# A change to a kernel

A Trainium2 kernel in raw Bass. Each change is traced through the code before it is run; then its result is given, and at the end why.

## The inputs

From the reference program:

~~~python
D_MODEL = 1024
BATCH = 1
SEQ = 1024
DEPTH = 2
N_A = DEPTH // 2
N_B = DEPTH - N_A
RET_HEADS = 4
RET_QK_DIM = D_MODEL // RET_HEADS
RET_V_DIM = 2 * D_MODEL // RET_HEADS
RET_CHUNK = 128
ROPE_BASE = 10000.0
RET_IN_WIDTH = 2 * RET_HEADS * RET_QK_DIM + 2 * RET_HEADS * RET_V_DIM
FOX_HEADS = 16
FOX_HEAD_DIM = D_MODEL // FOX_HEADS
Q_BLOCK = 128
FORGET_BIAS_CENTER = 2.0
D_FF = 4 * D_MODEL
EPS = 1e-6
MAX_POS_OFFSET = 4096
kernel_name = "yoco_retention_forgetting_attention_adaln"
_drawn_inputs = setup_inputs
def setup_inputs(seed: int = 0) -> dict:
    key = jax.random.key(seed)
    ks = jax.random.split(key, 24)
    f32 = jnp.float32
    D = D_MODEL
    def w(k, shape, fan_in, s=1.0):
        return jax.random.normal(k, shape, f32) * (s * fan_in ** -0.5)
    def gain(k, shape):
        return 1.0 + 0.02 * jax.random.normal(k, shape, f32)
    x = jax.random.normal(ks[0], (BATCH, SEQ, D), f32)
    c = jax.random.normal(ks[1], (BATCH, D), f32)
    offset = jax.random.randint(ks[2], (BATCH, 1), 0, MAX_POS_OFFSET, dtype=jnp.int32)
    positions = offset + jnp.arange(SEQ, dtype=jnp.int32)[None, :]
    return {
        "x": x,
        "c": c,
        "positions": positions,
        "norm_mix_gain": gain(ks[3], (DEPTH, D)),
        "norm_mlp_gain": gain(ks[4], (DEPTH, D)),
        "w_ada": w(ks[5], (DEPTH, D, 6 * D), D, 0.5),
        "b_ada": 0.02 * jax.random.normal(ks[6], (DEPTH, 6 * D), f32),
        "w_mlp_in": w(ks[7], (DEPTH, D, D_FF), D),
        "w_mlp_out": w(ks[8], (DEPTH, D_FF, D), D_FF),
        "ret_w_in": w(ks[9], (N_A, D, RET_IN_WIDTH), D),
        "ret_norm_gain": gain(ks[10], (N_A, RET_HEADS, RET_V_DIM)),
        "ret_w_out": w(ks[11], (N_A, RET_HEADS * RET_V_DIM, D), RET_HEADS * RET_V_DIM),
        "kv_norm_gain": gain(ks[12], (D,)),
        "kv_w_ada": w(ks[13], (D, 2 * D), D, 0.5),
        "kv_b_ada": 0.02 * jax.random.normal(ks[14], (2 * D,), f32),
        "kv_w": w(ks[15], (D, 2 * D + FOX_HEADS), D),
        "forget_bias": FORGET_BIAS_CENTER + 0.1 * jax.random.normal(ks[16], (FOX_HEADS,), f32),
        "k_norm_gain": gain(ks[17], (FOX_HEAD_DIM,)),
        "fox_w_in": w(ks[18], (N_B, D, 2 * D), D),
        "q_norm_gain": gain(ks[19], (N_B, FOX_HEAD_DIM)),
        "fox_w_out": w(ks[20], (N_B, D, D), D),
    }
def setup_inputs(seed=0):
    import zlib
    import numpy as np
    out = dict(_drawn_inputs(seed))
    spreads = {}
    factors = {'norm_mix_gain': 7.494,
     'norm_mlp_gain': 4.746,
     'ret_norm_gain': 8.0,
     'kv_norm_gain': 31.413,
     'kv_b_ada': 8.0,
     'forget_bias': 8.0,
     'k_norm_gain': 32.922,
     'q_norm_gain': 32.906}
    for name, (base, spread) in spreads.items():
        noise = np.random.default_rng([zlib.crc32(name.encode()), seed]).standard_normal(out[name].shape)
        drawn = base * np.exp(spread * noise) if base else spread * noise
        out[name] = __import__('jax').numpy.asarray(drawn.astype(out[name].dtype))
    for name, factor in factors.items():
        out[name] = (out[name] * factor).astype(out[name].dtype)
    return out
~~~

## The kernel

This version passes the check below. Parts that the changes do not touch are left out, as marked.

~~~python
from contextlib import ExitStack
import numpy as np
import concourse.bass as bass
from concourse import mybir
ALU = mybir.AluOpType
ACT = mybir.ActivationFunctionType
AX = mybir.AxisListType
F32 = mybir.dt.float32
F32R = mybir.dt.float32r
BF16 = mybir.dt.bfloat16
I32 = mybir.dt.int32
P = 128
D = 1024
S = 1024
KT = D // P
HALF = 512
RET_HEADS = 4
RET_DK = D // RET_HEADS
RET_DV = 2 * D // RET_HEADS
# ... lines 20 to 24 left out
W_QK, W_V = 0, 8
# ... lines 26 to 31 left out
A_QK, A_V, A_MLP0 = 8, 24, 56
# ... lines 33 to 36 left out
Z_RET, Z_MLP0, Z_FOX, Z_MLP1 = 0, 32, 36, 52
ZR_MLP1 = 36
# ... lines 39 to 44 stand in the diff
    def add(self, ins):
        ins.then_inc(self.sem, 1)
# ... lines 47 to 50 left out
    def loop(self, i, per, ahead=0):
        self.start, self.per = self.n, per
        self.run = i * per + ahead * per
# ... lines 54 to 57 left out
def build(nc, x, vec_a, vec_b, forget_bias, positions, w_ada, kv_w_ada, w_mlp_in, w_mlp_out, ret_w_in,
          ret_w_out, kv_w, fox_w_in, fox_w_out, ret_decay, out):
    with ExitStack() as ctx:
        def sem(name):
            return ctx.enter_context(nc.semaphore(name))
        def sb(name, shape, dt=F32):
            return ctx.enter_context(nc.sbuf_tensor(name, shape, dt))
        def region(nbytes, *layouts):
            base, sets = nc.sbuf_base, []
            for layout in layouts:
                with ExitStack() as scope:
                    sets.append([scope.enter_context(nc.sbuf_tensor(n, s, d)) for n, s, d in layout])
# ... lines 70 to 101 left out
        (misc,), (sq_high,), (q1_first, k1_first) = region(
            20 * 1024, [("misc", [P, 5, S], F32)], [("sq_high", [P, 2, S], F32R)], [("q1_first", [P, S], F32R), ("k1_first", [P, S], F32R)])
# ... lines 104 to 111 left out
        ada = sb("ada", [P, 112])
        bias_a = sb("bias_a", [P, 112])
        vec = sb("vec", [P, 67])
        c_act = sb("c_act", [P, KT])
        lane_sum = sb("lane_sum", [P, P])
        ada_lanes = sb("ada_lanes", [P, 32])
        mod = sb("mod", [P, 5, KT])
# ... lines 119 to 128 left out
        wf_raw = low_tiles[:, 1, 2 * P:3 * P].rearrange("p (k n) -> p k n", n=FOX_HEADS)
        relu_out = low_tiles[:]
# ... lines 131 to 137 stand in the diff
        slabs = (slab_h[:], slab_m, slab_s, slab_t[:])
        y_ret = misc[:, 0:2, :].rearrange("p a (b n) -> p (a b) n", n=HALF)
        y_sq = misc[:, 2, :].rearrange("p (b n) -> p b n", n=HALF)
        z_ret = misc[:, 3, :].rearrange("p (b n) -> p b n", n=HALF)
        rstd_ret = misc[:, 4, 0:HALF]
        y_acc = misc[:, 4, HALF:S]
        probs = misc[:, 0:4, :].rearrange("p a (b n) -> p (a b) n", n=HALF)
        y_fox = misc[:, 4, :]
        fv_first = stage[:, 4, :].rearrange("p (b n) -> p b n", n=P)
        qk_hi = misc[:, 3:5, :].bitcast(F32R)
# ... lines 148 to 151 left out
        f_hi_row, f_lo_row, plus_row = (misc[0:FOX_HEADS, n, :] for n in (1, 0, 2))
# ... lines 153 to 157 left out
        ada_ps, ada_ps_v, ada_ps_g = bank[6], bank[0], bank[3]
# ... lines 159 to 168 left out
        def h_temp(b, pos):
# ... lines 170 to 174 left out
            return misc[:, 2 + pos % 4 // 2, half(pos % 2)]
# ... lines 176 to 185 left out
        x_s = scratch("x_s", (KT, P, S))
        gate_k_s, gate_q_s = scratch("gate_k_s", (FOX_HEADS, 6, S)), scratch("gate_q_s", (FOX_HEADS, 4, S))
        const_ready, mean_ready = sem("const_ready"), sem("mean_ready")
        small_loaded, pos_loaded = sem("small_loaded"), sem("pos_loaded")
        stage_dma = [sem(f"stage_dma{i}") for i in range(8)]
        w_loaded = [sem(f"w_loaded{i}") for i in range(2)]
# ... lines 192 to 198 stand in the diff
        d_full, d_free = sem("d_full"), sem("d_free")
        sq_ready, sq_used, stat_full = sem("sq_ready"), sem("sq_used"), sem("stat_full")
        var_ready, rstd_done = sem("var_ready"), sem("rstd_done")
        xn_ready, h_hi_done, h_lo_done = sem("xn_ready"), sem("h_hi_done"), sem("h_lo_done")
        dve_step = sem("dve_step")
        vec_ps, vec_sb, mod_done = sem("vec_ps"), sem("vec_sb"), sem("mod_done")
        ada_acc_done, ada_ps_done, ada_read = sem("ada_acc_done"), sem("ada_ps_done"), sem("ada_read")
        ada_turned = sem("ada_turned")
        angle_ready, c_trig_done = sem("angle_ready"), sem("c_trig_done")
        rot_done = sem("rot_done")
# ... lines 209 to 298 left out
        V_ORDER, FV_ORDER = (0, 1, 2, 3, 4, 5, 6, 7), (2, 3, 4, 5, 6, 7, 0, 1)
# ... lines 300 to 304 left out
        FIRST_SRC = (1, 2, 4, 1, 2, 4)
        ring_of, pieces_of, holder, src_of, src_holder = [], [], {}, [], {}
        for b, kh in enumerate(SLABS):
            for i in range(7):
                mine = []
                for part in range(kh // 2):
# ... lines 311 to 314 left out
                    src = FIRST_SRC[e] if e < len(FIRST_SRC) else e % 4
# ... lines 316 to 323 left out
        for n, (b, i) in enumerate(P_OF):
# ... lines 325 to 327 left out
            for m in range(4):
                for at in ADDS[i]:
                    before = tile_adds.get((at, m), 0)
                    n_add += 1
                    adds_of.setdefault((n, m), []).append((at, before, n_add))
                    tile_adds[at, m] = n_add
        N_MID, N_ADD = n_mid, n_add
        def ring_a(t, slot):
            if slot == RING_X:
                return xa_hi[:] if t is w_hi else xa_lo[:]
            return t[:, slot // 2, slot % 2 * S:slot % 2 * S + S]
        def ring_b(t, slot):
            if slot == RING_X:
                return xb_hi[:] if t is z_hi else xb_lo[:]
# ... lines 342 to 344 left out
        A11, A12, A21, A22, S1 = range(5)
        PROD_A = (A11, A12, A11, S1, A21, A12, A22)
# ... lines 347 to 352 stand in the diff
            return 7 * (PAIRS_BEFORE[ph] + q) + n
        def copied(ph, q, n):
# ... lines 355 to 359 left out
        def quarter(hf, kh):
            return (slice(None), slice(4 * kh, 4 * kh + 4), half(hf))
        def raw_part(q, m, first, count):
            return w_raw[:, q % 2, :].rearrange("p (k u n) -> p u k n", u=2, n=P)[:, m, first:first + count, :]
        def split_part(t, first, count, n=HALF):
            flat = t[:].rearrange("p a n -> p (a n)")[:, first * HALF:(first + count) * HALF]
            return flat.rearrange("p (k n) -> p k n", n=n)
        def sum_rows(first, count):
            return xT[:, 4 + first:4 + first + count, half(1)]
        def gate_sum_rows(first, count):
            return misc[:, 3:5, :].rearrange("p a (b n) -> p (a b) n", n=HALF)[:, first:first + count, :]
        def in_batch(q, b, rows=sum_rows):
            raw = (lambda: raw_part(q, 0, 0, 8), lambda: rows(0, 2), lambda: rows(2, 2),
                   lambda: raw_part(q, 1, 4, 4))[b]()
            first, count, n = ((0, 2, P), (2, 2, HALF), (4, 2, HALF), (6, 1, P))[b]
# ... lines 375 to 429 left out
        def _(sp):
# ... lines 431 to 433 left out
            def load_pair(p, slot, src, first=False):
                if not first:
                    sp.wait_ge(lo_done, p - 1)
                dst = w_raw[:, slot, :].rearrange("p (k m) -> p k m", k=src.shape[1])
                sp.dma_start(dst, src).then_inc(w_loaded[slot], 16)
            def in_pair(w, col):
                return in_w(w)[:, :, bass.ds(col, 256)]
            def out_pair(w, row, j):
                rows = w[bass.ds(row, 512), :].rearrange("(k p) n -> p k n", p=P)
# ... lines 443 to 455 stand in the diff
                        col = w * D + g * 256
                        sp.dma_start(slabs[g][:, w, 4 * x:4 * x + 4, :], in_w(w_ada[0])[:, 4 * x:4 * x + 4, col:col + 256])\
                          .then_inc(slab_loaded[g][x if g < 3 else 0], 16)
            sp.wait_ge(stage_dma[4], 16)
            sp.wait_ge(mean_ready, 1)
            load_pair(0, 0, in_pair(ret_w_in, 0), first=True)
# ... lines 462 to 466 left out
            sp.wait_ge(a_full, 7)
# ... lines 468 to 494 stand in the diff
                else:
                    sp.wait_ge(split_lo_done, in_split(0, q - 2, 3))
                dst = w_raw[:, q % 2, :].rearrange("p (k m) -> p k m", k=KT)
# ... lines 498 to 518 stand in the diff
                sp.dma_start(xT[quarter(n // 2, n % 2)], x_quarter(n // 2, n % 2)).then_inc(x_moved[n], 16)
            with sp.Fori(1, RET_HEADS) as h:
                for j in range(2):
                    load_pair(h * 2 + (W_RET + j), j, out_pair(ret_w_out, h * 512, j))
            def mlp_loads(base, layer, d_end):
                for j in range(2):
                    load_pair(base + j, j, in_pair(w_mlp_in[layer], 256 * j))
# ... lines 526 to 528 left out
                def load_in(q):
# ... lines 530 to 533 left out
                    dst = w_raw[:, q % 2, :].rearrange("p (k m) -> p k m", k=KT)
                    sp.dma_start(dst, in_pair(w_mlp_in[layer], 512 + 256 * q)).then_inc(in_loaded[q % 2], 16)
# ... lines 536 to 546 left out
                def load_a(b, n, parts=(0, 1)):
                    kh, mh, kp = SLABS[b], n // 2, n % 2
                    row, each = (0, 16)[b] * P, kh // 2
                    src = w_mlp_out[layer][row:row + 2 * kh * P, mh * HALF:mh * HALF + HALF]
                    src = src.rearrange("(k two p) n -> two p k n", two=2, p=P)[kp]
                    for x in parts:
                        dst = blk_a[n][:, x * each * HALF:(x + 1) * each * HALF].rearrange("p (k n) -> p k n", n=HALF)
                        sp.dma_start(dst, src[:, x * each:x * each + each, :]).then_inc(blk_a_loaded[n][x], 16)
# ... lines 555 to 601 left out
            for g in range(2):
                for j in range(2):
                    load_pair(g * 2 + (W_FOX + j), j, out_pair(fox_w_out, g * 512, j))
                for h in range(9) if g == 0 else range(9, FOX_HEADS):
                    if h == 0:
                        sp.wait_ge(h_part_free, 1)
                        for dst, src in head_parts(1)[:4]:
                            sp.dma_start(dst, src).then_inc(second_qk_loaded, 16)
# ... lines 610 to 619 left out
        def _(pool):
# ... lines 621 to 626 left out
            for m in (ident, ident_b):
                if m is ident_b:
                    for t in range(3, 8):
                        pool.dma_start(xin[t], x[t * P:(t + 1) * P, :]).then_inc(stage_dma[t], 16)
                    pool.dma_start(misc[:, 4, :].bitcast(I32), positions.partition_broadcast(P)).then_inc(pos_loaded, 16)
# ... lines 632 to 641 left out
            def spill_v(dst, unit, a_base, order):
                for n in range(4):
                    slot = T_SLOT + n % 2
                    wait_run(a_free, unit * 8 + (a_base + 2 * n + 2))
                    rows = dst[order[2 * n] * P:(order[2 * n] + 2) * P, bass.ds(unit * HALF, HALF)]
# ... lines 647 to 649 left out
            def sum_squares(a):
                for hf in range(2):
                    squares_before, sums_before = 16 * a - 8 + 8 * hf, 13 * (a - 1) + 7 * hf
                    for k in range(1, 8 - hf):
# ... lines 654 to 656 left out
                        before = squared[:, 0, half(hf)] if k == 1 else rstd[:, half(hf)]
# ... lines 658 to 665 left out
            pool.wait_ge(rot_done, 8)
            def load_decay(h, in_tile, q_tile, done):
                dec = ret_decay[bass.ds(h, 1)]
                for dst, src in ((in_tile[:, 0:P], dec[:, :, 0:P].rearrange("a p n -> p (a n)")),
                                 (in_tile[:, P:388], dec[:, :, 0:260].rearrange("a p n -> p (a n)")),
                                 (q_tile, dec[:, 0:1, 0:260].rearrange("a b n -> (a b n)").partition_broadcast(P))):
                    pool.dma_start(dst, src).then_inc(done, 16)
# ... lines 673 to 682 left out
            for dst, src, n in ((rk_first[:], qk_s[8:10, :, 0:HALF].rearrange("a p n -> p a n"), 3),
# ... lines 684 to 686 left out
                pool.dma_start(dst, src).then_inc(ret_first_loaded, 16)
            spill_gates(NG - 1)
            pool.wait_ge(in_full, full(0, NG, 0))
            def load_head(h):
                def tokens(src, first, hf):
                    return src[bass.ds(first, 2), :, hf * HALF:(hf + 1) * HALF].rearrange("a p n -> p a n")
                for hf in range(2):
# ... lines 694 to 698 left out
                    rows = v_s[cols, bass.ds(h * RET_DV, RET_DV)].rearrange("(b p) n -> p b n", p=P)
                    pool.dma_start(rv[:, 4 * hf:4 * hf + 4, :], rows).then_inc(ret_loaded[hf], 16)
# ... lines 701 to 704 left out
            for dst, src in ((rq[:, :, upper], qk_s[0:2, :, upper].rearrange("a p n -> p a n")),
                             (rk[:, :, upper], qk_s[8:10, :, upper].rearrange("a p n -> p a n")),
                             (rv[:, 4:8, :], v_s[upper, 0:RET_DV].rearrange("(b p) n -> p b n", p=P))):
                pool.dma_start(dst, src).then_inc(ret_second_loaded, 16)
# ... lines 709 to 716 left out
            def mlp(layer):
                def load_b(e):
                    n = prod_of[e]
                    b, i = P_OF[n]
                    src, before, _ = src_of[e]
                    first = (0, 8)[b] + 2 * pieces_of[n].index(e)
                    if before is not None:
                        pool.wait_ge(ring_b_lo, layer * NE + before + 1)
                    pool.dma_start(misc[:, src, :].rearrange("p (k n) -> p k n", n=HALF),
                                 t_s[i, first:first + 2].rearrange("k p n -> p k n")).then_inc(piece_b_loaded[src], 16)
# ... lines 727 to 770 left out
            def load_qk(h, done, first=0):
                for dst, src in head_parts(h)[first:]:
                    pool.dma_start(dst, src).then_inc(done, 16)
            def load_v(h):
# ... lines 775 to 777 left out
                pool.dma_start(dst[:, :, at:at + 64], rows).then_inc(done, 16)
# ... lines 779 to 817 left out
        def _(act):
            def log_and_exp():
                nc.scalar.preload_act_table_set("natural_log_exp_and_others")
            def prep(p, slot, first=False):
                act.wait_ge(w_loaded[slot], (p // 2) * 16 + 16 if isinstance(p, int) else p * 8 + (16 - 8 * slot))
# ... lines 823 to 831 left out
            def root(n, src, dst, scale):
                act.wait_ge(stat_full, n)
                nc.scalar.activation(dst, src, ACT.Ln, scale=scale, bias=EPS).then_inc(var_ready, 1)
# ... lines 835 to 838 left out
            def h_high(b, pos):
                hf, k = h_item(b, pos)
                act.wait_ge(xn_ready, 16 * b + pos + 1)
                nc.scalar.activation(h_hi[:, k, half(hf)], h_temp(b, pos), ACT.Identity,
                                     bias=ada[:, H_SHIFT[b] + k:H_SHIFT[b] + k + 1]).then_inc(h_hi_done, 1)
# ... lines 844 to 942 left out
            def gate_high(q, b):
# ... lines 944 to 954 left out
                nc.scalar.activation(hi, raw, ACT.Copy).then_inc(split_hi_done, 1)
# ... lines 956 to 1064 left out
            def mlp(layer, w_base, a_base, ready_base, z_base):
# ... lines 1066 to 1069 left out
                def t_high(i):
                    raw, hi, _ = t_tiles(i)
# ... lines 1072 to 1076 left out
                    nc.scalar.activation(hi, raw, ACT.Copy).then_inc(split_hi_done, 1)
                def in_high(q, b):
                    raw, hi, _ = in_batch(q, b)
# ... lines 1080 to 1087 left out
                    nc.scalar.activation(hi, raw, ACT.Copy).then_inc(split_hi_done, 1)
# ... lines 1089 to 1103 left out
                def high(e):
# ... lines 1105 to 1108 left out
                    slot, before = ring_of[e]
                    if before is not None:
                        wait_piece_free(act, layer, before)
# ... lines 1112 to 1123 left out
                    src, _, nth = src_of[e]
                    act.wait_ge(piece_b_loaded[src], 16 * (layer * SRC_LOADS[src] + nth))
                    nc.scalar.activation(ring_b(z_hi, slot), misc[:, src, :], ACT.Copy).then_inc(ring_b_hi, 1)
# ... lines 1127 to 1243 left out
            nc.scalar.activation(f_hi_row.bitcast(F32R), misc[0:FOX_HEADS, 0, :], ACT.Copy).then_inc(f_log_hi, 1)
# ... lines 1245 to 1291 left out
        def _(dve):
            step = Tally(dve_step)
            TT, TS, STT = nc.vector.tensor_tensor, nc.vector.tensor_scalar, nc.vector.scalar_tensor_tensor
            def chain(ins):
                step.add(ins)
                dve.wait_ge(dve_step, step.now())
            def prep(p, slot):
                dve.wait_ge(hi_done, p + 1)
# ... lines 1300 to 1311 stand in the diff
                if k == KT - 1:
# ... lines 1313 to 1326 stand in the diff
                    in1=vec[:, gain_at:gain_at + KT], op0=ALU.add, op1=ALU.mult).then_inc(mod_done, 1)
                dve.wait_ge(mod_done, b + 4)
# ... lines 1329 to 1334 left out
            def h_low(b, pos):
                hf, k = h_item(b, pos)
                dve.wait_ge(h_hi_done, 16 * b + pos + 1)
                STT(out=h_lo[:, k, half(hf)], in0=h_temp(b, pos), scalar=ada[:, H_SHIFT[b] + k:H_SHIFT[b] + k + 1],
                    in1=h_hi[:, k, half(hf)].bitcast(F32), op0=ALU.add, op1=ALU.subtract).then_inc(h_lo_done, 1)
            def normed(b, first, last):
                for pos in range(first, last):
# ... lines 1342 to 1358 left out
            nc.vector.tensor_copy(lane_sum[:, 32:P].rearrange("p (a n) -> p a n", n=32),
                                  diagonal.unsqueeze(1).broadcast_to([P, 3, 32])).then_inc(ada_turned, 1)
            dve.wait_ge(vec_ps, 2)
            nc.vector.tensor_copy(bias_a[:], bank[7][:, 0:112]).then_inc(vec_sb, 1)
# ... lines 1363 to 1375 left out
            def part(g, x):
                if g < 3:
                    dve.wait_ge(slab_loaded[g][x], 32)
                else:
                    dve.wait_ge(slab_loaded[g][0], 64)
                for k in range(4 * x, 4 * x + 4):
                    raw = slabs[g][:, :, k, :]
# ... lines 1383 to 1387 left out
                    ins = STT(out=ada_part, in0=raw, scalar=c_act[:, k:k + 1], in1=ada_part, op0=ALU.mult, op1=ALU.add)
                    if k + 1 < KT:
                        chain(ins)
                    else:
                        ins.then_inc(part_done, 1)
            def first_columns(g):
# ... lines 1394 to 1396 left out
                ins = TT(both(ada), mod_ps(g)[:, 0:4].rearrange("p (w k) -> p w k", k=2), both(bias_a), ALU.add)
                if g < 3:
                    chain(ins)
                else:
                    ins.then_inc(ada_read, 2)
                    dve.wait_ge(ada_read, 2)
# ... lines 1403 to 1430 left out
            prep(W_QK + 1, 1)
# ... lines 1432 to 1439 left out
            chain(nc.vector.tensor_copy(posf, misc[:, 4, :].bitcast(I32)))
# ... lines 1441 to 1444 left out
                chain(STT(out=angle, in0=posf, scalar=-c, in1=angle, op0=ALU.mult, op1=ALU.add))
# ... lines 1446 to 1457 stand in the diff
                chain(TT(t2, x2, sinT[:], ALU.mult))
# ... lines 1459 to 1461 left out
                TT(x2, x2, t1, ALU.add).then_inc(rot_done, 1)
# ... lines 1463 to 1482 stand in the diff
                    if j % 2 == 0:
# ... lines 1484 to 1497 stand in the diff
                plus = ((1, 0), (1, 1), (1, 1), (0, 1))[i]
                minus = (quarter(0, 0), quarter(0, 0), quarter(1, 0), quarter(1, 1))[i]
# ... lines 1500 to 1510 left out
            def gate_t_low(i):
                raw, hi, lo = gate_t_tiles(i)
                dve.wait_ge(split_hi_done, t_split(0, i))
                TT(lo, raw, hi.bitcast(F32), ALU.subtract).then_inc(split_lo_done, 1)
# ... lines 1515 to 1526 left out
            def gate_low(q, b):
                raw, hi, lo = in_batch(q, b, gate_sum_rows)
                dve.wait_ge(split_hi_done, in_split(0, q, b))
                TT(lo, raw, hi.bitcast(F32), ALU.subtract).then_inc(split_lo_done, 1)
            def gate_add(q, n):
# ... lines 1532 to 1534 left out
                if n < 2:
                    dve.wait_ge(stage_dma[T_SLOT + 1 - n], T_G + 16 * q)
# ... lines 1537 to 1558 stand in the diff
            gate_t_low(2)
# ... lines 1560 to 1566 stand in the diff
            for q in range(NG):
                chunk = 10 + q // 2
                if q:
                    gate_low(q, 3)
                if q + 1 < NG:
# ... lines 1572 to 1578 stand in the diff
                    gate_low(q + 1, 1)
                for n in range(3):
                    gate_add(q, n)
                if q + 1 < NG:
                    gate_low(q + 1, 2)
# ... lines 1584 to 1590 stand in the diff
                STT(out=x_half, in0=bank[ring[q % 4]], scalar=ada[:, gate + q % 8:gate + q % 8 + 1],
                    in1=x_half, op0=ALU.mult, op1=ALU.add).then_inc(d_free, 1)
# ... lines 1593 to 1626 left out
            dve.wait_ge(ada_read, 14)
            def ret_head(h, add, first=False):
# ... lines 1629 to 1669 left out
                def add_squares(hf, v):
# ... lines 1671 to 1673 left out
                    before = y_sq[:, 0, :] if v == 1 else y_acc
                    TT(y_acc, before, y_sq[:, v % 2, :], ALU.add).then_inc(ysq_added, 1)
# ... lines 1676 to 1725 left out
            def mlp(layer, w_base, a_base, z_base, ready_base, gate):
                def square(s, j, out):
                    dve.wait_ge(a_free, s * 4 + (a_base + j + 1))
                    src = relu_out[:, j % 2, :]
                    if len(out.shape) == 3:
                        src = src.rearrange("p (b n) -> p b n", n=HALF)
                    TT(out, src, src, ALU.mult).then_inc(z_ready, 1)
# ... lines 1733 to 1743 left out
                def token_sums(i):
# ... lines 1745 to 1751 left out
                    for k in range(4) if i else ():
                        if i == 2:
                            t3 = xT[:, k, half(1)]
                            dve.wait_ge(in_sum_done, t_summed(layer + 1, 1))
                            ins = STT(out=t3, in0=xT[:, 4 + k, half(1)], scalar=shift_diff[:, k:k + 1], in1=t3,
                                      op0=ALU.add, op1=ALU.subtract)
                        elif i == 1:
                            t2 = xT[:, 4 + k, half(1)]
                            dve.wait_ge(in_sum_done, t_summed(layer + 1, 2 + k))
                            ins = STT(out=t2, in0=t2, scalar=ada[:, at + 4 + k:at + 5 + k], in1=xT[:, k, half(0)],
                                      op0=ALU.add, op1=ALU.subtract)
                        else:
                            t4 = xT[:, 4 + k, half(0)]
                            dve.wait_ge(in_sum_done, t_summed(layer + 1, 6 + k))
                            ins = STT(out=t4, in0=t4, scalar=ada[:, at + 4 + k:at + 5 + k], in1=xT[:, 4 + k, half(1)],
                                      op0=ALU.add, op1=ALU.subtract)
                        ins.then_inc(in_sum_done, 1)
                def t_low(i):
                    raw, hi, lo = t_tiles(i)
                    dve.wait_ge(split_hi_done, t_split(layer + 1, i, FIRST_HI))
                    TT(lo, raw, hi.bitcast(F32), ALU.subtract).then_inc(split_lo_done, 1)
# ... lines 1773 to 1783 left out
                def in_low(q, b):
                    raw, hi, lo = in_batch(q, b)
                    dve.wait_ge(split_hi_done, in_split(layer + 1, q, b, FIRST_HI))
                    TT(lo, raw, hi.bitcast(F32), ALU.subtract).then_inc(split_lo_done, 1)
# ... lines 1788 to 1803 left out
                def relu_square(out, src):
                    STT(out=out, in0=src, scalar=0.0, in1=src, op0=ALU.max, op1=ALU.mult).then_inc(c_squared, 1)
# ... lines 1806 to 1839 left out
                def add_product(n):
# ... lines 1841 to 1843 left out
                    for m in range(4):
                        dve.wait_ge(o_full, layer * 4 * NP + 4 * n + m + 1)
                        for (mh, th), before, _ in adds_of[n, m]:
                            if before:
                                dve.wait_ge(o_read, layer * N_ADD + before)
# ... lines 1849 to 2083 left out
        def _(pe):
            MM = nc.tensor.matmul
            mean_of_all = mean_all[:, 0:1].broadcast_to([P, P])
            def split_product(outs, hi, lo, b_hi, b_lo, k, last_k, begin, end, first_k=0):
                first, last = k == first_k, k == last_k
# ... lines 2089 to 2100 left out
            def in_unit(p, slot, u, a_job, a_par):
                if u == 0:
                    pe.wait_ge(lo_done, p + 1)
                pe.wait_ge(a_free, a_job - 1)
                outs = (bank[2 * a_par], bank[2 * a_par + 1])
                for k in range(KT):
                    split_product(outs, in_part(w_hi, slot, u, k), in_part(w_lo, slot, u, k), h_hi, h_lo, k,
                                  KT - 1, w_begun if (u == 0 and k == 0) else None, a_full)
# ... lines 2109 to 2143 left out
                m.then_inc(stat_full, 1)
            def sums_after(a):
# ... lines 2146 to 2155 stand in the diff
            nc.tensor.transpose(bank[7][:, 0:112], rows_a, ident[0:112, 0:112]).then_inc(vec_ps, 1)
            nc.tensor.transpose(bank[7][:, 128:195], rows_b, ident[0:67, 0:67]).then_inc(vec_ps, 1)
            def x_turn(t):
# ... lines 2159 to 2163 left out
                for f in range(KT):
# ... lines 2165 to 2230 left out
            def v_unit(i, w_base, a_base, order, between=None, upper_free=None):
                for slot in range(2):
                    pe.wait_ge(lo_done, i * 2 + (w_base + slot + 1))
                    for n, t in enumerate(order):
                        if slot == 0 and n in (0, 2):
                            pe.wait_ge(a_free, i * 8 + (a_base - (n == 0)))
                        if slot == 0 and t == 4 and upper_free:
                            pe.wait_ge(*upper_free)
                        tokens = slice(t * P, (t + 1) * P)
                        for k in range(4):
                            kt, cols = slot * 4 + k, slice(k * HALF, (k + 1) * HALF)
                            m = MM(bank[t], h_hi[:, kt, tokens], w_hi[:, slot, cols], start=kt == 0, stop=False)
                            if n == 0 and k == 0:
                                m.then_inc(w_begun, 1)
                            MM(bank[t], h_hi[:, kt, tokens], w_lo[:, slot, cols], start=False, stop=False)
                            m = MM(bank[t], h_lo[:, kt, tokens], w_hi[:, slot, cols], start=False, stop=kt == KT - 1)
                        if slot == 1:
                            m.then_inc(a_full, 1)
                        if slot == 1 and t == 5 and between:
                            pe.wait_ge(a_free, i * 8 + (a_base + 1))
                            between()
# ... lines 2252 to 2275 left out
            def in_body(i, w_base, a_base, after=None, b=None, between=None, half_way=None):
                if b is not None:
                    in_two_units(i * 2 + w_base, 0, i * 4 + a_base, a_base % 2, b, between or half_way)
                    for j in (2, 3):
                        in_unit(i * 2 + (w_base + 1), 1, j % 2, i * 4 + (a_base + j), (a_base + j) % 2)
                        if after and j == 2:
                            after(0)
                            after(1)
                    return
                for j in range(4):
                    in_unit(i * 2 + (w_base + j // 2), j // 2, j % 2, i * 4 + (a_base + j), (a_base + j) % 2)
                    if after and j:
                        after(j - 1)
                if after:
                    after(3)
# ... lines 2291 to 2317 left out
            first_units()
            for j in (2, 3):
# ... lines 2320 to 2338 stand in the diff
                def turn(c):
# ... lines 2340 to 2346 left out
                    for b in range(2):
                        for d in range(2):
                            tokens, at = slice((2 * c + b) * P, (2 * c + b + 1) * P), b * C + d * P
# ... lines 2350 to 2382 left out
                def inside(c):
                    pe.wait_ge(score_done, h * 4 + (c + 1))
                    if c == 0 and first:
                        pe.wait_ge(ada_read, 14)
# ... lines 2387 to 2408 left out
                    pe.wait_ge(ysq_added, h * 6 + (3 * hf + 3))
                    MM(bank[7 if hf else 4], mean_of_all, y_acc, start=True, stop=True).then_inc(yvar_full, 1)
# ... lines 2411 to 2417 stand in the diff
                turn(1)
# ... lines 2419 to 2443 left out
            def mlp(layer, w_base, a_base, d_base, z_base, b, between, after):
                def product(n):
                    i, at = P_OF[n][1], (n + 1) % 2 * 4
                    for e in pieces_of[n]:
# ... lines 2448 to 2450 left out
                        for k in range(2):
                            first = e == pieces_of[n][0] and k == 0
                            last = e == pieces_of[n][-1] and k == 1
# ... lines 2454 to 2643 left out
def kernel(x, c, positions, norm_mix_gain, norm_mlp_gain, w_ada, b_ada, w_mlp_in, w_mlp_out, ret_w_in,
# ... lines 2645 to 2651 left out
    ahead = np.arange(S)[None, :] - np.arange(P)[:, None]
# ... lines 2653 to 2676 left out
~~~

## The check

Each version is built for the chip and then run in the instruction-level simulator with its race detector on. The run must end, and the outputs must be finite and agree with the reference within bounds. A version can fail by a data race, a semaphore race, a deadlock, NaN or inf, wrong values, a read of memory that it has not written, or a refusal by the build. The simulator fills memory that was never written with NaN and refuses most reads of bytes that still belong to an earlier tile.

## Change 1, to the kernel above

~~~diff
--- before.py
+++ after.py
@@ -39,6 +39,7 @@
 E_QK, E_V, E_FK, E_FV, E_FQ, E_OG = 16, 80, 80, 112, 112, 144
 T_V, T_G, T_FK, T_FV, T_FQ = 16, 144, 272, 272, 336
 ADA0, ADA1, ADAKV = 0, 48, 96
+ADA_GROUPS = ((2,), (3,), (4,), (5,), (6,), (7,), (8,), (9,), (10,), (11,), (12,), (13,))
 class Tally:
     def __init__(self, sem):
         self.sem, self.n, self.run = sem, 0, 0
@@ -131,7 +132,7 @@
         t_stage = misc[:, 0:4, :].rearrange("p a (b n) -> p (a b) n", n=HALF)
         p_copy = low_tiles[:].rearrange("p a (b n) -> p (a b) n", n=HALF)
         c22_kept = misc[:, 4, 0:HALF]
-        ada_raw = misc[:, 0:2, :]
+        ada_ring = [misc[:, at, :] for at in (0, 1, 3, 4)]
         ada_acc = misc[:, 2, :]
         ada_part = low_tiles[:, 1, HALF:S].rearrange("p (a n) -> p a n", n=2 * P)
         slab_m, slab_s = (t[:, 0:4, :].rearrange("p (w a) (b n) -> p w (a b) n", w=2, n=2 * P) for t in (misc, stage))
@@ -192,7 +193,7 @@
         slab_loaded = [[sem(f"slab_loaded{g}_{x}") for x in range(2)] for g in range(3)] + [[sem("slab_loaded3")]]
         part_done, columns_full = sem("part_done"), sem("columns_full")
         x_evacuated, h_made = sem("x_evacuated"), sem("h_made")
-        ada_loaded = [sem(f"ada_loaded{i}") for i in range(2)]
+        ada_loaded = [sem(f"ada_loaded{i}") for i in range(2)] + slab_loaded[0]
         hi_done, lo_done = sem("hi_done"), sem("lo_done")
         w_begun = sem("w_begun")
         a_full, a_free = sem("a_full"), sem("a_free")
@@ -347,6 +348,13 @@
         SUMS = ((S1, A21, A22, ALU.add), (A21, A11, A21, ALU.subtract), (A11, S1, A11, ALU.subtract),
                 (A12, A12, A11, ALU.subtract))
         SUM_OF = {3: 0, 4: 1, 2: 2, 5: 3}
+        ADA_WIDE = 64
+        ada_slot, ada_held, ada_count = [], [], []
+        for n in range(96):
+            slot = n % (4 if n < ADA_WIDE else 2)
+            ada_held.append(max((e for e in range(n) if ada_slot[e] == slot), default=None))
+            ada_count.append(16 * ada_slot.count(slot) + (16 if slot < 2 else 48))
+            ada_slot.append(slot)
         NQ = 14
         PAIRS_BEFORE, T_SUMS = (0, 8, 22), (10, 13, 13)
         def full(ph, q, n):
@@ -443,13 +451,20 @@
                 return rows[:, :, j * 512:(j + 1) * 512]
             def half_pair(w, j, col):
                 return w[j * 512:(j + 1) * 512, bass.ds(col, 512)].rearrange("(k p) n -> p k n", p=P)
-            def ada_load(chunk, k, w, col):
-                if isinstance(chunk, int) and chunk == 2 and k < 2:
+            def ada_load(chunk, k):
+                n = (chunk - 2) * 8 + k
+                if ada_held[n] is None:
                     sp.wait_ge(columns_full, 4)
+                    if ada_slot[n] == 3:
+                        sp.wait_ge(angle_ready, 1)
                 else:
-                    sp.wait_ge(ada_acc_done, chunk * 8 + (k - 17))
-                sp.dma_start(ada_raw[:, k % 2, :], w[k * P:(k + 1) * P, bass.ds(col, 1024)])\
-                  .then_inc(ada_loaded[k % 2], 16)
+                    sp.wait_ge(ada_acc_done, ada_held[n] + 1)
+                w = kv_w_ada if chunk >= 12 else w_ada[chunk // 6]
+                col = chunk % 6 * 1024
+                sp.dma_start(ada_ring[ada_slot[n]], w[k * P:(k + 1) * P, col:col + 1024]).then_inc(ada_loaded[ada_slot[n]], 16)
+            def ada_loads(chunk, first, last):
+                for k in range(first, last):
+                    ada_load(chunk, k)
             def load_slab(g):
                 for x in range(2):
                     for w in range(2):
@@ -468,27 +483,25 @@
             sp.wait_ge(sq_ready, 7)
             load_pair(1, 1, in_pair(ret_w_in, 256), first=True)
             load_slab(3)
-            def body(p, srcs, chunk, w_a, col_a, ahead=False):
-                if ahead:
-                    for j in range(2):
-                        load_pair(p + (2 + j), j, srcs[j])
-                for j in range(2):
-                    if not ahead:
-                        load_pair(p + (2 + j), j, srcs[j])
-                    for k in range(4 * j, 4 * j + 4):
-                        ada_load(chunk, k, w_a, col_a)
-            body(W_QK, [in_pair(ret_w_in, 512 + 256 * j) for j in range(2)], 2, w_ada[0], 2048, True)
-            with sp.Fori(1, 3) as i:
-                body(i * 2 + W_QK, [in_pair(ret_w_in, i * 512 + 512 + 256 * j) for j in range(2)],
-                     i + 2, w_ada[0], i * 1024 + 2048)
+            def key_pair(p):
+                load_pair(p, p % 2, in_pair(ret_w_in, 256 * p))
+            def value_pair(p):
+                load_pair(p, p % 2, half_pair(ret_w_in, p % 2, 2048 + (p - W_V) // 2 * 512))
             def x_quarter(hf, kh):
                 return x_s[4 * kh:4 * kh + 4, :, half(hf)].rearrange("k p n -> p k n")
-            body(W_V - 2, [half_pair(ret_w_in, j, 2048) for j in range(2)], 5, w_ada[0], 5120)
+            key_pair(2)
+            key_pair(3)
+            for i in range(4):
+                for j in range(2):
+                    if i:
+                        (key_pair if i < 3 else value_pair)(2 * i + 2 + j)
+                    ada_loads(2 + i, 4 * j, 4 * j + 4)
             for n in range(4):
                 sp.dma_start(x_quarter(n // 2, n % 2), xT[quarter(n // 2, n % 2)]).then_inc(x_moved[n], 16)
-            with sp.Fori(0, 3) as i:
-                body(i * 2 + W_V, [half_pair(ret_w_in, j, i * 512 + 2560) for j in range(2)],
-                     i + 6, w_ada[1], i * 1024)
+            for i in range(3):
+                for j in range(2):
+                    value_pair(W_V + 2 * i + 2 + j)
+                    ada_loads(6 + i, 4 * j, 4 * j + 4)
             def load_gate(q):
                 if q < 2:
                     sp.wait_ge(lo_done, W_V + 7 + q)
@@ -498,21 +511,16 @@
                 sp.dma_start(dst, in_pair(ret_w_in, 4096 + 256 * q)).then_inc(in_loaded[q % 2], 16)
             for j in range(2):
                 load_gate(j)
-                for k in range(4 * j, 4 * j + 4):
-                    ada_load(9, k, w_ada[1], 3072)
+                ada_loads(9, 4 * j, 4 * j + 4)
             for q in range(NG):
-                w_a, col_a = ((w_ada[1], 4096), (w_ada[1], 5120), (kv_w_ada, 0), (kv_w_ada, 1024))[q // 2]
-                k0 = 4 * (q % 2)
-                for k in range(k0, k0 + 2):
-                    ada_load(10 + q // 2, k, w_a, col_a)
+                ada_loads(10 + q // 2, q % 2 * 4, q % 2 * 4 + 2)
                 if q + 2 < NG:
                     load_gate(q + 2)
                 else:
                     j = q + 2 - NG
                     sp.wait_ge(split_lo_done, in_split(0, q, 3))
                     load_pair(W_RET + j, j, out_pair(ret_w_out, 0, j), first=True)
-                for k in range(k0 + 2, k0 + 4):
-                    ada_load(10 + q // 2, k, w_a, col_a)
+                ada_loads(10 + q // 2, q % 2 * 4 + 2, q % 2 * 4 + 4)
             sp.wait_ge(c_added, added(0, NG - 1, 3))
             sp.wait_ge(ret_second_loaded, 48)
             for n in range(4):
@@ -1300,12 +1308,14 @@
                 TT(w_lo[:, slot, :], w_raw[:, slot, :], w_hi[:, slot, :].bitcast(F32), ALU.subtract)\
                     .then_inc(lo_done, 1)
             def ada_tile(chunk, k):
-                dve.wait_ge(ada_loaded[k % 2], (chunk - 2) * 64 + (16 * (k // 2) + 16))
-                raw = ada_raw[:, k % 2, :]
+                n = (chunk - 2) * 8 + k
+                dve.wait_ge(ada_loaded[ada_slot[n]], ada_count[n])
+                raw = ada_ring[ada_slot[n]]
                 if k == 0:
+                    dve.wait_ge(ada_turned, chunk - 1)
                     ins = TS(ada_acc, raw, c_act[:, 0:1], None, ALU.mult)
                 else:
-                    dve.wait_ge(ada_acc_done, chunk * 8 + (k - 16))
+                    dve.wait_ge(ada_acc_done, n)
                     ins = STT(out=ada_acc, in0=raw, scalar=c_act[:, k:k + 1], in1=ada_acc,
                               op0=ALU.mult, op1=ALU.add)
                 ins.then_inc(ada_acc_done, 1)
@@ -1313,14 +1323,18 @@
                     ada_turn(chunk)
             def ada_turn(chunk):
                 dve.wait_ge(ada_acc_done, chunk * 8 - 8)
-                nc.vector.tensor_reduce(ada_lanes[:], ada_acc.rearrange("p (b n) -> p b n", n=32), AX.X, ALU.add,
-                                        apply_transpose=True).then_inc(ada_turned, 1)
-            def ada_lane_columns(chunk, src=ada_ps):
-                dve.wait_ge(ada_ps_done, chunk - 1)
-                cols = bass.ds(chunk * 8, 8)
+                at = [group.index(chunk) for group in ADA_GROUPS if chunk in group][0]
+                nc.vector.tensor_reduce(ada_lanes[:, 32 * at:32 * at + 32], ada_acc.rearrange("p (b n) -> p b n", n=32),
+                                        AX.X, ALU.add, apply_transpose=True).then_inc(ada_turned, 1)
+            def ada_tiles(chunk, first, last):
+                for k in range(first, last):
+                    ada_tile(chunk, k)
+            def ada_lane_columns(g, src=ada_ps):
+                dve.wait_ge(ada_ps_done, g + 1)
+                cols = slice(ADA_GROUPS[g][0] * 8, ADA_GROUPS[g][-1] * 8 + 8)
                 for a in range(4):
                     rows = slice(32 * a, 32 * a + 32)
-                    ins = TT(ada[rows, cols], src[rows, a:32:4], bias_a[rows, cols], ALU.add)
+                    ins = TT(ada[rows, cols], src[rows, a:32 * len(ADA_GROUPS[g]):4], bias_a[rows, cols], ALU.add)
                 ins.then_inc(ada_read, 1)
             def modulation(b, scale_at, gain_at):
                 STT(out=mod[:, b, :], in0=ada[:, scale_at:scale_at + KT], scalar=1.0,
@@ -1446,12 +1460,11 @@
             TS(sinT[:], angle, PI, -PI, ALU.min, ALU.max).then_inc(angle_ready, 1)
             dve.wait_ge(angle_ready, 1)
             STT(out=cosT[:], in0=sinT[:], scalar=-1.0, in1=sinT[:], op0=ALU.mult, op1=ALU.max).then_inc(angle_ready, 1)
-            def ada_tiles(chunk, j):
-                for k in ((0, 1, 2), (3, 4, 5), (6, 7), ())[j]:
-                    ada_tile(chunk, k)
             dve.wait_ge(c_trig_done, 3)
             def rotary(unit, j):
                 dve.wait_ge(a_free, unit + (A_QK + j + 2))
+                if unit + j:
+                    dve.wait_ge(rot_done, (unit + j) // 2)
                 x1, x2 = stage[:, j, :], stage[:, j + 1, :]
                 t1, t2 = stage[:, T_SLOT, :], stage[:, T_SLOT + 1, :]
                 step.add(TT(t1, x1, sinT[:], ALU.mult))
@@ -1463,20 +1476,16 @@
             def first_trip():
                 prep(W_QK + 2, 0)
                 rotary(0, 0)
-                for k in range(3):
-                    ada_tile(2, k)
+                ada_tiles(2, 0, 3)
                 rotary(0, 2)
             def second_trip():
                 prep(W_QK + 3, 1)
-                for k in range(3, KT):
-                    ada_tile(2, k)
+                ada_tiles(2, 3, 8)
                 rotary(4, 0)
                 prep(W_QK + 4, 0)
-                for k in range(4):
-                    ada_tile(3, k)
-                ada_lane_columns(2)
-                for k in range(4, KT):
-                    ada_tile(3, k)
+                ada_tiles(3, 0, 4)
+                ada_lane_columns(0)
+                ada_tiles(3, 4, 8)
                 rotary(4, 2)
             def qk_trip(i, before=None):
                 for j in range(4):
@@ -1484,14 +1493,14 @@
                         prep(i * 2 + (W_QK + j // 2 + 1), (j // 2 + 1) % 2)
                     if before and j == 1:
                         before()
-                    ada_tiles(i + 2, j)
+                    ada_tiles(i + 2, *((0, 3), (3, 6), (6, 8), (8, 8))[j])
                     if j == 3:
-                        ada_lane_columns(i + 2)
+                        ada_lane_columns(i)
                     if j % 2:
                         rotary(i * 4, j - 1)
             first_trip()
             second_trip()
-            qk_trip(2, before=lambda: ada_lane_columns(3))
+            qk_trip(2, before=lambda: ada_lane_columns(1))
             qk_trip(3)
             def gate_t_sums(i):
                 out = xT[(quarter(0, 0), quarter(1, 1), quarter(1, 0), quarter(0, 1))[i]]
@@ -1537,22 +1546,21 @@
                 TT(g_tiles[:, row, :], gate_banks(q)[at], g_kept[kept], ALU.add).then_inc(c_added, 1)
             def v_trip(i):
                 prep(i * 2 + (W_V + 1), 1)
-                for k in range(KT):
-                    ada_tile(i + 6, k)
+                ada_tiles(i + 6, 0, 8)
                 if i < 3:
                     prep(i * 2 + (W_V + 2), 0)
             v_trip(0)
             for n in range(4):
                 dve.wait_ge(x_moved[n], 16)
             gate_t_sums(0)
-            ada_lane_columns(6, ada_ps_v)
+            ada_lane_columns(4, ada_ps_v)
             v_trip(1)
             gate_t_sums(2)
-            ada_lane_columns(7, ada_ps_v)
+            ada_lane_columns(5, ada_ps_v)
             v_trip(2)
             gate_t_sums(1)
             gate_t_sums(3)
-            ada_lane_columns(8, ada_ps_v)
+            ada_lane_columns(6, ada_ps_v)
             gate_t_low(0)
             v_trip(3)
             gate_sums(0)
@@ -1560,7 +1568,7 @@
             gate_t_low(1)
             gate_low(0, 0)
             gate_low(0, 1)
-            ada_lane_columns(9, ada_ps_v)
+            ada_lane_columns(7, ada_ps_v)
             gate_low(0, 2)
             gate_t_low(3)
             gate_low(0, 3)
@@ -1572,7 +1580,7 @@
                     gate_sums(q + 1)
                     gate_low(q + 1, 0)
                 if q and q % 2 == 0:
-                    ada_lane_columns(chunk - 1, ada_ps_g)
+                    ada_lane_columns(chunk - 3, ada_ps_g)
                 for k in range(4 * (q % 2), 4 * (q % 2) + 2):
                     ada_tile(chunk, k)
                 if q + 1 < NG:
@@ -1584,7 +1592,7 @@
                 for k in range(4 * (q % 2) + 2, 4 * (q % 2) + 4):
                     ada_tile(chunk, k)
             prep(W_RET, 0)
-            ada_lane_columns(13, ada_ps_g)
+            ada_lane_columns(11, ada_ps_g)
             def add_job(d_job, q, gate, ring):
                 dve.wait_ge(d_full, d_job + (q + 1))
                 x_half = xT[:, q % 8, half(q // 8)]
@@ -2146,10 +2154,11 @@
                 return lambda hf, n: norm_sums(a, 0) if (hf, n) == (1, 1) else None
             def sums_between(a):
                 return lambda hf, k: norm_sums(a, 1) if (hf, k) == (0, 3) else None
-            def ada_sums(chunk, ada_ps=ada_ps):
-                pe.wait_ge(ada_turned, chunk)
-                pe.wait_ge(ada_read, chunk)
-                MM(ada_ps[:, 0:32], lane_sum[:], ada_lanes[:], start=True, stop=True,
+            def ada_sums(g, ada_ps=ada_ps):
+                width = 32 * len(ADA_GROUPS[g])
+                pe.wait_ge(ada_turned, ADA_GROUPS[g][-1])
+                pe.wait_ge(ada_read, g + 2)
+                MM(ada_ps[:, 0:width], lane_sum[:], ada_lanes[:, 0:width], start=True, stop=True,
                    skip_group_check=True).then_inc(ada_ps_done, 1)
             pe.wait_ge(const_ready, 4)
             pe.wait_ge(small_loaded, 48)
@@ -2320,19 +2329,19 @@
                 in_unit(W_QK + 1, 1, j % 2, A_QK + j, (A_QK + j) % 2)
             in_two_units(W_QK + 2, 0, A_QK + 4, A_QK % 2, 0)
             in_unit(W_QK + 3, 1, 0, A_QK + 6, A_QK % 2)
+            ada_sums(0)
+            in_unit(W_QK + 3, 1, 1, A_QK + 7, (A_QK + 1) % 2)
+            in_body(2, W_QK, A_QK, b=0, half_way=lambda hf, k: ada_sums(1) if (hf, k) == (0, KT - 1) else None)
             ada_sums(2)
-            in_unit(W_QK + 3, 1, 1, A_QK + 7, (A_QK + 1) % 2)
-            in_body(2, W_QK, A_QK, b=0, half_way=lambda hf, k: ada_sums(3) if (hf, k) == (0, KT - 1) else None)
-            ada_sums(4)
             in_body(3, W_QK, A_QK, b=0)
-            ada_sums(5)
-            with pe.Fori(0, 4) as i:
+            ada_sums(3)
+            for i in range(4):
                 pe.wait_ge(ada_read, i + 6)
-                v_unit(i, W_V, A_V, V_ORDER, lambda: ada_sums(i + 6, ada_ps=ada_ps_v))
+                v_unit(i, W_V, A_V, V_ORDER, lambda: ada_sums(i + 4, ada_ps=ada_ps_v))
             pe.wait_ge(ada_read, 10)
             for q in range(NG):
                 in_products(0, q, ((A_V + 25, A_V + 26, A_V + 27), (A_MLP0, 0, 0)), gate_t_tiles, gate_banks,
-                            (lambda: ada_sums(9 + q // 2, ada_ps=ada_ps_g)) if q and q % 2 == 0 else None)
+                            (lambda: ada_sums(7 + q // 2, ada_ps=ada_ps_g)) if q and q % 2 == 0 else None)
             def ret_head(h, after=None, first=False):
                 def of(c):
                     return (rq_first, rk_first, rv_first) if first and c < 2 else (rq, rk, rv)
@@ -2411,7 +2420,7 @@
                 turn(0)
                 score(0)
                 if first:
-                    ada_sums(13, ada_ps=ada_ps_g)
+                    ada_sums(11, ada_ps=ada_ps_g)
                 state(0)
                 score(1)
                 inside(0)
~~~

### Trace

1. Hunks in order.
- `ADA_GROUPS`: twelve single-chunk groups, chunks 2 to 13.
- `ada_ring`: misc rows 0, 1, 3, 4 instead of rows 0 and 1. `ada_acc` stays in row 2.
- `ada_loaded`: two own semaphores plus both of `slab_loaded[0]`.
- Tables `ada_slot`, `ada_held`, `ada_count` for 96 loads.
- SP: new `ada_load`, `ada_loads`, `key_pair`, `value_pair`; Fori loops unrolled.
- DVE: `ada_tile`, `ada_turn`, `ada_tiles`, `ada_lane_columns` reindexed; `rotary` gains a `rot_done` wait.
- PE: `ada_sums` indexed by group; the V loop is unrolled.

2. Tables by hand. n=0..3 have slots 0..3 and held None. n=4 has slot 0, held 0. n=63 has slot 3, held 59. n=64 has slot 0, held 60; n=65 has slot 1, held 61; n=66 has slot 0, held 64; n=95 has slot 1, held 93. Counts for slot 0: n=0 gives 16, n=4 gives 32, n=60 (16th) gives 256, n=64 gives 272. The last is the 32nd, 512, below the old 48 loads times 16 = 768. For slot 2, n=2 gives 48, and n=62 gives 16*15+48 = 288.

3. Do the slab semaphores start at 32? `load_slab` increments `slab_loaded[0][x]` once for each w in 0, 1, so 32 per x. The first ring load makes 48, equal to `ada_count[2]`. Can that increment meet the wait `dve.wait_ge(slab_loaded[g][x], 32)`? The first load of each slot has `sp.wait_ge(columns_full, 4)`, reached after all four groups' columns. The increments to `columns_full` are in left-out lines; its old use guarded the reuse of slab rows 0 and 1 in the same way. Group 0's 32 is waited on by DVE before its parts, so the two uses are ordered.

4. Can two DMAs in flight share a semaphore? The Trainium skill's DMA page warns that early engine completions of a second can fill the first's count. Load n with held h waits `ada_acc_done >= h+1`, an increment on the instruction of tile h, which itself waited on that slot's full count. So each semaphore has one load in flight. This also orders DVE's read of the row before the overwrite: n=4 waits 1, n=64 waits 61, n=66 waits 65.

5. Row 4 first use. Pool's DMA puts positions in `misc[:, 4, :]`, and DVE copies it to `posf` through `chain`. Slot 3 is row 4. n=3 also waits `angle_ready >= 1`, incremented by `TS(sinT[:], angle, ...)`, after the chained copy. The second `angle_ready` increment follows a DVE wait on 1, so the value is unambiguous. Could SP stall for ever there? Pairs 0 to 3 and all slabs were issued before, and DVE's angle code follows `prep(W_QK + 1, 1)`, which needs pair 1 only. No cycle.

6. Row 3 first use. `slab_m` spans rows 0 to 3, guarded by `columns_full`. `h_temp` names rows 2 and 3 in one branch; the branch test is left out. If batch 0 used it, `key_pair(3)` makes SP wait `lo_done >= 2`, whose increment is from `prep(W_QK + 1, 1)`; any batch-0 `h_low` calls would be in left-out lines. Whether they all stand before it is not printed, but the V and QK products need the complete h, and `ada_acc` in row 2 has the same constraint. Where `posf` and `angle` lie is also left out. `angle` in row 3 would be a hazard for slot 2, but no printed line puts it there.

7. Rows 3 and 4 at the end. `gate_sum_rows` views `misc[:, 3:5, :]`. Wide use covers n<64, that is chunks 2 to 9. DVE does chunk 9 in `v_trip(3)`, and `gate_sums(0)` comes after it in program order. The last wide load, n=63, has been waited on by then. Chunks 10 to 13 use rows 0 and 1 only, as `ADA_WIDE = 64` gives. The `gate_t_tiles` locations, used by `gate_t_low(0)` before `v_trip(3)`, are left out.

8. Addresses. Chunk 2 reads `w_ada[0]` col 2048; chunk 5, 5120; chunk 6, `w_ada[1]` col 0; chunk 9, 3072; chunk 11, 5120; chunk 12, `kv_w_ada` col 0; chunk 13, 1024. All equal the removed arguments. Pair 4: 256*4 = 1024, the old i=1, j=0. Pair 7: 1792. Pair 8: half 0, col 2048; pair 10: 2560; pair 15: half 1, col 3584. Slot p%2 equals the old j. The order of pairs among ada loads is kept: pairs 2 and 3 first, then chunk 2; each later pair before its four tiles; pairs 8 and 9 with chunk 5.

9. Deadlock by SP order? Old load n waited `chunk*8+k-17` = n-1; the new wide wait is n-3, weaker, and the narrow wait is n-1 as before. Only the `angle_ready` wait is additional, closed in step 5.

10. DVE accumulator. For chunk c, k=0 waits `ada_turned >= c-1`. The `lane_sum` copy gives 1, turn(2) gives 2. For c=2 the wait is 1, for c=3 it is 2: the previous turn has read `ada_acc` before the overwrite. For k>0, `ada_acc_done >= n`: chunk 2, k=1 waits 1; chunk 13, k=7 waits 95. `ada_turn(13)` waits 96. The Vector page says DRAIN does not make same-engine RAW safe; these waits do.

11. `ada_lanes` remains 32 wide. `at` is always 0, so slice 0:32 fits; `width` is 32. WAR with PE: turn(3) runs in `ada_tiles(3, 4, 8)`, after `ada_lane_columns(0)` waited `ada_ps_done >= 1`. In qk_trip(2), columns(1) runs at j=1 before the turn at j=2. Chunk 5 follows columns(2); each V chunk and each gate chunk follows the column read of its predecessor. Closed.

12. PE values. `ada_sums(g)` waits `ada_turned` chunk and `ada_read` g+2. Group 0: 2 and 2, the 2 from `first_columns`. Group 11: 13 and 13. Old values agree. Gate q=2: group 8 = chunk 10; q=4: 9; q=6: 10; the final one is 11. DVE's `chunk - 3` at q=2 is 11-3 = 8. `wait_ge(ada_read, 14)` matches 2+12. Columns slice chunk*8 to chunk*8+8, and `a:32:4` gives 8 columns, equal in shape. The V loop uses groups 4 to 7 with banks unchanged; Python i keeps every wait value.

13. `rotary` wait. Calls (0,0), (0,2), (4,0), ... (12,2) give waits none, 1, 2, ... 7. Each call ends with `TT(x2, ...).then_inc(rot_done, 1)`, and Pool's `wait_ge(rot_done, 8)` fits one increment for each of eight calls. Call m waits for exactly m. It cannot hang.

14. Names. `ada_ring`, the tables and `ADA_GROUPS` precede their uses; `ada_tiles` is defined before `first_trip`. The removed `ada_raw` has no printed use left. SBUF does not grow.

15. Weighing: no count, address or order fault appears in the printed lines. The riskiest access is the slot 2 and 3 DMA into misc rows 3 and 4. Row 4 is closed by `sp.wait_ge(angle_ready, 1)` and the end by `n < ADA_WIDE`; row 3 depends partly on left-out users. The forecast is a pass, with a data race as the remaining risk.

Verdict before the run: it passes the check (chance of passing: 84 in 100).

### Result

The version passed the check. It also gave the right result on a Trainium2 chip.

## Why change 1 passed

A near version failed with a data race:

~~~text
RaceCondition: Single-core race (core 0)
WRITE(misc) without proper synchronization with prior op READ(misc) which is DVE instruction #72, but this WRITE is only synchronized with DVE instructions through #71. The current op is SDMA packets on HWDGE queue of SP (qSPDynamicHW) engines 0,1,2,3,4,5,6,7,8,9,10,11,12,13,14,15 (#26 on engine 0).
Prior Instruction I-5358 : DVE TensorCopy wait:S[pos_loaded]>=16 out=[dt.float32@stage_set+4096:[[6144, 128], [1, 1024]]] in=[dt.int32@misc_set+4096:[[5120, 128], [1, 1024]]]  update:S[dve_step]++1
[cut]
~~~

From that version to this one:

~~~diff
--- before.py
+++ after.py
@@ -456,4 +456,6 @@
                 if ada_held[n] is None:
                     sp.wait_ge(columns_full, 4)
+                    if ada_slot[n] == 3:
+                        sp.wait_ge(angle_ready, 1)
                 else:
                     sp.wait_ge(ada_acc_done, ada_held[n] + 1)
~~~

The easiest place to break is slot 3 of the new ring. `ada_ring` puts that slot in `misc[:, 4, :]`, where Pool's DMA has placed the positions and which DVE reads in `chain(nc.vector.tensor_copy(posf, misc[:, 4, :].bitcast(I32)))`. Load n=3 has `ada_held` None, so no `ada_acc_done` wait covers it, and `columns_full >= 4` says nothing of that copy.

The near version lacks `if ada_slot[n] == 3: sp.wait_ge(angle_ready, 1)`. Its message names the pair by kind: an SP-queue DMA writing misc against I-5358, a DVE TensorCopy that waits for `pos_loaded` and reads int32 from `misc_set+4096`. Counted in elements, that is row 4 of 1024. The write was ordered with DVE only through #71; the copy is #72. The DMA is likely load n=3.

In this version `angle_ready` rises first on `TS(sinT[:], angle, ...)`, which DVE issues after the chained copy has completed. One wait therefore orders SP's write behind the read, and also behind Pool's positions DMA, which the copy waited for.

Later reuse is held by `ada_acc_done >= ada_held[n] + 1`, and `ADA_WIDE = 64` keeps rows 3 and 4 out of the ring once `gate_sum_rows` uses them. The rule comes from the code and the message: a DMA overwrite needs a semaphore path from the last reader when that reader is a compute instruction of another engine.

The trace in hindsight. The forecast was right. Step 5 decided it: it found the positions copy and the `angle_ready` wait that the near version lacks. Step 9 is false in "the narrow wait is n-1 as before": n=64 waits 61 and n=65 waits 62, both n-3; n-1 holds from n=66. The waits are still safe, since each covers its own slot's last reader. Step 6 is false in "`ada_acc` in row 2 has the same constraint": DVE writes row 2, so there DVE must have waited for the earlier users, while an SP DMA writes row 3, so there SP must have. Steps 3, 6 and 7 rested partly on left-out lines (`columns_full` increments, possible batch-0 `h_temp` users, `gate_t_tiles`). The simulator pass settles those doubts for the checker, and the chip run gave the right result. The message places `posf` in `stage_set`, outside misc row 3; it leaves `angle` open.

To carry over. When a DMA ring gains slots in a buffer with earlier users, list the last reader of each new row and check that the first load into it waits on a semaphore incremented after that reader. A guard written for the old rows need not cover a new one.
